# A change to a kernel

A Trainium2 kernel in Tile. Each change is traced through the code before it is run; then its result is given, and at the end why.

## The inputs

From the reference program:

~~~python
D_MODEL = 1024
BATCH = 1
SEQ = 128
DEPTH = 1
DEC_BATCH = 1
DEC_SEQ = 512
PAST_LEN = 128
GRID_W = 64
FFT_GROUPS = 4
FFT_GC = 128
FFT_W = FFT_GROUPS * FFT_GC
SGU_GROUPS = 4
SGU_GC = 128
SGU_W = SGU_GROUPS * SGU_GC
SGU_CHUNK = 128
GLA_H = 4
GLA_DK = 128
GLA_DV = 256
GLA_LR = 16
GLA_GATE_NORM = 16.0
GLA_CHUNK = 64
D_FF = 2816
N_BRANCH = 3
N_ADA = 6
LN_EPS = 1e-5
SPLITS = [FFT_W, SGU_W, SGU_W, GLA_H * GLA_DK, GLA_H * GLA_DK, GLA_H * GLA_DV, GLA_H * GLA_DV, 2 * GLA_LR, N_BRANCH * D_MODEL]
D_IN = sum(SPLITS)
kernel_name = "hybrid_fourier_sgu_gla_diffusion_step"
_first_inputs = setup_inputs
_narrow_inputs = setup_inputs
~~~

The reference program's inputs, by name, type and shape:

~~~text
x_prompt: float32 [1, 128, 1024]
x_sample: float32 [1, 512, 1024]
state_gla: float32 [1, 1, 2, 4, 128, 256]
c: float32 [1, 1024]
c_ctx: float32 [1024]
w_in: float32 [1, 1024, 7712]
b_merge: float32 [1, 3, 1024]
w_fft_out: float32 [1, 512, 1024]
sgu_g: float32 [1, 512]
sgu_ws: float32 [1, 4, 128, 128]
sgu_b: float32 [1, 4, 128]
w_sgu_out: float32 [1, 512, 1024]
gla_w2: float32 [1, 2, 16, 512]
gla_b: float32 [1, 2, 512]
gla_norm_g: float32 [1, 256]
w_gla_out: float32 [1, 1024, 1024]
w_o: float32 [1, 1024, 1024]
ln1_g: float32 [1, 1024]
ln1_b: float32 [1, 1024]
w_ada: float32 [1, 1024, 6144]
b_ada: float32 [1, 6144]
w_up: float32 [1, 1024, 5632]
w_dw: float32 [1, 3, 3, 2816]
b_dw: float32 [1, 2816]
w_down: float32 [1, 2816, 1024]
ln2_g: float32 [1, 1024]
ln2_b: float32 [1, 1024]
~~~

## The kernel

This version passes the check below. Parts that the changes do not touch are left out, as marked.

~~~python
import math
from contextlib import ExitStack
import numpy as np
import concourse.bass as bass
import concourse.tile as tile
from concourse import mybir
from concourse._compat import with_exitstack
F32 = mybir.dt.float32
F32R = mybir.dt.float32r
I32 = mybir.dt.int32
U32 = mybir.dt.uint32
AF = mybir.ActivationFunctionType
ALU = mybir.AluOpType
PSUM = bass.MemoryType.PSUM
P = 128
D = 1024
KT = D // P
TP = 128
TS = 512
T = TP + TS
NT = T // P
H = 4
DK = 128
DV = 256
LR = 16
CH = 64
DFF = 2816
NF = DFF // P
PARTS = [range(0, 6), range(6, 14), range(14, 22)]
N_CHUNKS = 152
VL = DV + 2 * LR
LAG = 12
HOOK = 2, 4
FFT_FILL = 8, 2
MANUAL3 = {mybir.EngineType.PE, mybir.EngineType.DVE, mybir.EngineType.Activation}
GRID_W = 64
GRID_H = TS // GRID_W
NFQ = 258
EPS = 1e-5
ALPHA = 2.0 ** 0.25
MAGIC = float(0x5F3759DF - 0x400000 - 0x40000000)
HALVES = ((0, 320), (320, 320))
TILES = ((0, 384), (384, 256))
C_A, C_U, C_SV, C_Q, C_K, C_V, C_R, C_LR, C_GM = 0, 512, 1024, 1536, 2048, 2560, 3584, 4608, 4640
PB_ADA, PB_MERGE, PB_GLAB, PB_GNORM, PB_SGUG, PB_BDW, PB_WDW = 0, 32, 56, 64, 66, 70, 92
N_PAR = PB_WDW + 9 * NF
CI_ID, CI_MF, CI_MB, CI_SB, CI_S2 = 0, 128, 256, 384, 640
N_CST = CI_S2 + 2
# ... lines 49 to 87 left out
def pack_params(w):
    def cols(v):
        v = v.reshape(-1)
        return v.reshape(v.size // P, P).T
    ba = w["b_ada"].reshape(6, D)
    gb = w["gla_b"].reshape(2, H, DK)
    return np.concatenate(
        [cols(ba[1]), cols(ba[0]), cols(ba[4]), cols(ba[3]), cols(w["b_merge"]), cols(gb),
         cols(w["gla_norm_g"]), cols(w["sgu_g"]), cols(w["b_dw"]), cols(w["w_dw"])],
        axis=1,
    )
# ... lines 99 to 102 left out
    same = (m // CH) == (l // CH)
# ... lines 104 to 122 left out
def layer_kernel(ctx, tc, wst, wada, par, cst, ftab, ttab, cond, x, state, sgub, wst_t, rows, bg, y, snew):
    nc = tc.nc
    V, A, PE = nc.vector, nc.scalar, nc.tensor
    plan = {}
    names = {"n": 0}
    def nm(s):
        names["n"] += 1
        return f"{s}_{names['n']}"
    cp = ctx.enter_context(tc.tile_pool(name="cp", bufs=1))
    strm = ctx.enter_context(tc.tile_pool(name="strm", bufs=2))
    hp = ctx.enter_context(tc.tile_pool(name="hp", bufs=16))
    gop = ctx.enter_context(tc.tile_pool(name="gop", bufs=16))
    mp = ctx.enter_context(tc.tile_pool(name="mp", bufs=8))
    pps = ctx.enter_context(tc.tile_pool(name="pps", bufs=2, space=PSUM))
    p1s = ctx.enter_context(tc.tile_pool(name="p1s", bufs=4, space=PSUM))
    def ppt(s="pp"):
        return pps.tile([P, 2, 512], F32, tag="pp", name=nm(s))
    def p1t(s="p1"):
        return p1s.tile([P, 512], F32, tag="p1", name=nm(s))
    def ht():
        return hp.tile([P, T], F32R, tag="h", name=nm("h"))
    def got(dt=F32R):
        return gop.tile([P, T], dt, tag="go", name=nm("go"))
    def mt():
        return mp.tile([P, T], F32, tag="m", name=nm("m"))
    def pv(pp):
        return pp[:, :, 0:320]
    def tv(t):
        return t.rearrange("p (a b) -> p a b", a=2)
    def low(out, src, hi):
        V.tensor_tensor(out, src, hi.bitcast(F32), op=ALU.subtract)
    def raw_chunk(src):
        r = strm.tile([P, 1024], F32, tag="raw", name=nm("raw"))
        nc.sync.dma_start(out=r, in_=src)
        return r
    def ada_chunk(pool, i):
        r = pool.tile([P, 4 * NFQ], F32, tag="rawa", bufs=2, name=nm("rawa"))
        nc.sync.dma_start(out=r[:, 0:1024], in_=wada[i])
        return r
    def raw_weights(*spec):
        i = plan.setdefault(spec, len(plan))
        return raw_chunk(wst[i])
    def chunk(*spec):
        return split(raw_weights(*spec))
    def split(r):
        wh = strm.tile([P, 1024], F32R, tag="wh", bufs=4, name=nm("wh"))
        wl = strm.tile([P, 1024], F32R, tag="wl", bufs=4, name=nm("wl"))
        A.copy(wh, r)
        low(wl, r, wh)
        return wh, wl
    def mm3(out, l, r, start, stop):
        PE.matmul(out, lhsT=l[0], rhs=r[0], start=start, stop=False)
        PE.matmul(out, lhsT=l[0], rhs=r[1], start=False, stop=False)
        PE.matmul(out, lhsT=l[1], rhs=r[0], start=False, stop=stop)
    def sl(pair, s):
        return pair[0][:, s], pair[1][:, s]
    def proj_cm(pp, w, acts, off=0):
        for _ in proj_steps(pp, w, acts, off):
            pass
    def proj_steps(pp, w, acts, off=0):
        n = len(acts)
        for o, (g0, gn) in zip((pp[:, 0], pp[:, 1]), HALVES):
            for k in range(n):
                mm3(o[:, 0:gn], sl(w, slice(off + k * P, off + (k + 1) * P)),
                    sl(acts[k], slice(g0, g0 + gn)), k == 0, k == n - 1)
                yield
    def proj_step(banks, w, acts, k):
        for o, (g0, gn) in zip(banks, HALVES):
            mm3(o[:, 0:gn], sl(w, slice(k * P, (k + 1) * P)), sl(acts[k], slice(g0, g0 + gn)),
                k == 0, k == KT - 1)
    def newton_steps(pool, var, n, pre, scale=1.0):
        hv = pool.tile([P, n], F32, tag=pre + "hv", name=nm(pre + "hv"))
        yy = pool.tile([P, n], F32, tag=pre + "y", name=nm(pre + "y"))
        tt = pool.tile([P, n], F32, tag=pre + "t", name=nm(pre + "t"))
# ... lines 197 to 211 left out
        return yy, steps()
    def newton(pool, var, n, pre, scale=1.0):
        yy, steps = newton_steps(pool, var, n, pre, scale)
        for _ in steps:
            pass
        return yy
    def weave(*streams):
        streams = [iter(s_) for s_ in streams]
        while streams:
            for s_ in list(streams):
                try:
                    f = next(s_)
                except StopIteration:
                    streams.remove(s_)
                    continue
                if f is not None:
                    f()
    def stats(pool, src, pre):
        n = src.shape[1] // 512
        st = pool.tile([P, n, 6], F32, tag=pre + "st", name=nm(pre + "st"))
        mv = pool.tile([P, 2], F32, tag=pre + "mv", name=nm(pre + "mv"))
        for i in range(n):
            V.bn_stats(st[:, i, :], src[:, i * 512:(i + 1) * 512])
        V.bn_aggr(mv, st.rearrange("p a b -> p (a b)"))
        return mv[:, 0:1], newton(pool, mv[:, 1:2], 1, pre)
    def bc(ap, n):
        return ap.to_broadcast(list(ap.shape[:-1]) + [n])
    cs_t = cp.tile([P, N_CST], F32, name="cst")
    par_t = cp.tile([P, N_PAR], F32, name="par")
    ident = cs_t[:, CI_ID:CI_ID + P]
# ... lines 242 to 244 left out
    selb = cp.tile([P, 256], F32R, name="selb")
    half = cp.tile([P, 26], F32, name="half")
    mod = cp.tile([P, 2, KT, 4], F32, name="mod")
    csil = cp.tile([P, KT, 32], F32, name="csil")
    Tz = [cp.tile([P, P], F32, name=f"tz{i}") for i in range(2)]
    Uz = [cp.tile([P, P], F32, name=f"uz{i}") for i in range(2)]
    def pcol(base, i):
        return par_t[:, base + i:base + i + 1]
    def ada_cm(pool, which, j, raws, pa=None):
# ... lines 254 to 261 left out
        part = pool.tile([P, 256], F32, tag="adap", bufs=2, name=nm("adap"))
        A.copy(part, pa[:, 0:256])
        def spread():
            pb = pa[:, 256:260]
            for i in range(2):
                PE.matmul(pb[:, 2 * i:2 * i + 2], lhsT=part[:, i * P:(i + 1) * P], rhs=sel2,
                          start=True, stop=True)
            V.tensor_scalar(mod[:, which, j, 0:2], pb[:, 0:2], pcol(PB_ADA, 16 * which + j), 1.0,
                            op0=ALU.add, op1=ALU.add)
            V.tensor_scalar(mod[:, which, j, 2:4], pb[:, 2:4], pcol(PB_ADA, 16 * which + 8 + j), None,
                            op0=ALU.add)
        return spread
    def ada_row(pool, out, which, n0):
        pas, parts = {}, {}
        def step(g, nh, load):
            if g == 0:
                pas[nh] = p1t("adar")
            pa = pas[nh]
            for i, r in enumerate(load(n0 + nh * 4 + g)):
                PE.matmul(pa[32 * g:32 * g + 32, :], lhsT=csil[:, 2 * g + i, :], rhs=r,
                          start=(i == 0), stop=(i == 1))
        def take(nh):
            parts[nh] = pool.tile([P, 512], F32, tag="adar", bufs=2, name=nm("adar"))
            if nh:
                V.tensor_copy(parts[nh], pas[nh])
            else:
                A.copy(parts[nh], pas[nh])
        def finish(nh):
            part = parts[nh]
            brow = pool.tile([2, 512], F32, tag="brow", bufs=1, name=nm("brow"))
            nc.sync.dma_start(out=brow, in_=bg[which, nh * 512:(nh + 1) * 512].partition_broadcast(2))
            hi = pool.tile([P, 512], F32R, tag="adah", bufs=1, name=nm("adah"))
            lo = pool.tile([P, 512], F32R, tag="adal", bufs=1, name=nm("adal"))
# ... lines 295 to 303 left out
    def ada_halves(r):
        return [r[:, i * 512:(i + 1) * 512] for i in range(2)]
    def ada_pair(i):
        pair = [mt()[:, 0:512] for _ in range(2)]
        for e, r in enumerate(pair):
            nc.sync.dma_start(out=r, in_=wada[i, :, e * 512:(e + 1) * 512])
        return pair
    def norm_stats(pool, a, sums, junk, pre):
        nmu = pool.tile([P, 1], F32, tag=pre + "nmu", name=nm(pre + "nmu"))
        ssq = pool.tile([P, 1], F32, tag=pre + "ssq", name=nm(pre + "ssq"))
        if len(sums) == 2:
            V.tensor_scalar(nmu, sums[0], sums[1], -1.0 / D, op0=ALU.add, op1=ALU.mult)
        else:
            V.tensor_scalar(nmu, sums[0], -1.0 / D, None, op0=ALU.mult)
        A.activation(junk, a, AF.Square, bias=nmu, accum_out=ssq)
        return nmu, newton(pool, ssq, 1, pre, 1.0 / D)
    def modulate(hi, tmp, src, which, k, cd, eng):
        sc = mod[:, which, k, cd:cd + 1]
        sh = mod[:, which, k, 2 + cd:3 + cd]
        A.activation(hi, src, AF.Identity, bias=sh, scale=sc)
        if eng is A:
            A.activation(tmp, src, AF.Identity, bias=sh, scale=sc)
        else:
            V.tensor_scalar(tmp, src, sc, sh, op0=ALU.mult, op1=ALU.add)
    A.preload_act_table_set("natural_log_exp_and_others")
    first = {}
    with tc.tile_pool(name="p0", bufs=1, reuse_waits="tile") as p0:
        xa = p0.tile([P, NT, D], F32, name="xa")
        cc = p0.tile([P, KT, 2], F32, name="cc")
        ce = p0.tile([P, KT, 2], F32, name="ce")
        zero = p0.tile([P, P], mybir.dt.bfloat16, name="zero")
        raws = {}
        def load_ada(k):
            for i in range(2):
                r = p0.tile([P, 1024], F32, tag="wa", bufs=6, name=nm("wa"))
                nc.sync.dma_start(out=r, in_=wada[2 * k + i])
                raws[k, i] = r
        def load_first(name, spec):
            r = raw_weights(*spec)
            wh = strm.tile([P, 1024], F32R, tag="wh", bufs=4, name=nm("wh"))
            wl = strm.tile([P, 1024], F32R, tag="wl", bufs=4, name=nm("wl"))
            first[name] = wh, wl
            fill[name] = r
# ... lines 347 to 369 left out
        def col(tag, n=1):
            return p0.tile([P, n], F32, name=nm(tag))
        def fill_h(name):
            A.copy(first[name][0], fill[name])
        def fill_l(name):
            low(first[name][1], fill[name], first[name][0])
        def turn_x(t):
            pp = ppt("xT")
            flat = pp.rearrange("p a b -> p (a b)")
            for k in range(KT):
                PE.transpose(flat[:, k * P:(k + 1) * P], xa[:, t, k * P:(k + 1) * P], ident)
            return flat
        def turn_halves(t):
            out = [p1t("xT"), p1t("xT")]
            for k in range(KT):
                PE.transpose(out[k // 4][:, (k % 4) * P:(k % 4 + 1) * P], xa[:, t, k * P:(k + 1) * P], ident)
            return out
        def warm(o, n):
            for _ in range(n):
                PE.matmul(o[:, 0:P], lhsT=zero, rhs=zero, start=True, stop=True)
        def make_h(k):
            tmp = p0.tile([P, T], F32, tag="htmp", bufs=2, name=nm("htmp"))
            hi, lo = ht(), ht()
            c = slice(k * P, (k + 1) * P)
            modulate(hi[:, 0:TP], tmp[:, 0:TP], xa[:, 0, c], 0, k, 0, V)
            v4 = lambda a: a[:, TP:].rearrange("p (t n) -> p t n", n=P)
            modulate(v4(hi), v4(tmp), xa[:, 1:NT, c], 0, k, 1, V)
            low(lo, tmp, hi)
            h.append((hi, lo))
        def bn(t):
            st = p0.tile([P, 2, 6], F32, name=nm("st"))
            mv = col("mv", 2)
            ops = [lambda i=i: V.bn_stats(st[:, i, :], xa[:, t, i * 512:(i + 1) * 512]) for i in range(2)]
            return mv, ops + [lambda: V.bn_aggr(mv, st.rearrange("p a b -> p (a b)"))]
        def sums(t):
            s_ = col("sum")
            junk = p0.tile([P, D], mybir.dt.bfloat16, tag="junk", bufs=1, name=nm("junk"))
            A.activation(junk, xa[:, t, :], AF.Identity, accum_out=s_)
            return s_, col("nmu"), col("var")
        def squares(t, s_, nmu, var):
            V.tensor_scalar(nmu, s_, -1.0 / (32 * D), None, op0=ALU.mult)
            junk = p0.tile([P, D], mybir.dt.bfloat16, tag="junk", bufs=1, name=nm("junk"))
            A.activation(junk, xa[:, t, :], AF.Square, bias=nmu, scale=1.0 / 32, accum_out=var)
        def apply_v(t, mu, rs):
            V.tensor_scalar(xa[:, t, :], xa[:, t, :], mu, rs, op0=ALU.subtract, op1=ALU.mult)
        def apply_a(t, nmu, rs):
            V.tensor_scalar(nmu, nmu, 32.0, rs, op0=ALU.mult, op1=ALU.mult)
            A.activation(xa[:, t, :], xa[:, t, :], AF.Identity, bias=nmu, scale=rs)
        ada = lambda k: ada_cm(p0, 0, k, [raws[k, i] for i in range(2)])
        with tc.manual_schedule(engines=MANUAL3):
            V.memset(zero, 0.0)
            V.memset(csil, 0.0)
            for i in range(2):
                V.memset(Tz[i], 0.0)
                V.memset(Uz[i], 0.0)
            wm = p1t("warm")
            warm(wm, 70)
            A.activation(ce, cc, AF.Exp, scale=-1.0)
            s1 = sums(1)
            mv0, ops = bn(0)
            weave(ops)
            r0, st = newton_steps(p0, mv0[:, 1:2], 1, "s0")
            weave(st, [lambda: V.tensor_scalar(ce, ce, 1.0, None, op0=ALU.add), lambda: V.reciprocal(ce, ce),
                       lambda: V.tensor_tensor(csil[:, :, 0:2], cc, ce, op=ALU.mult), None, None, None,
                       lambda: squares(1, *s1)])
            apply_v(0, mv0[:, 0:1], r0)
# ... lines 436 to 441 left out
            mv4, ops = bn(4)
            weave(st1, st2, [None, lambda: squares(3, *s3)] + ops)
            apply_a(1, s1[1], r1)
            A.copy(xa[:, 0, :], t0)
            warm(wm, 72)
            r3, st3 = newton_steps(p0, s3[2], 1, "s3")
# ... lines 448 to 450 left out
            t1 = turn_x(1)
            A.copy(xa[:, 1, :], t1)
            apply_a(3, s3[1], r3)
            apply_v(4, mv4[:, 0:1], r4)
# ... lines 455 to 463 left out
            fill_h("vl0")
            A.copy(xa[:, 3, :], t3)
            fill_l("vl0")
            make_h(0)
            qb = ppt("q")
            vlast = ppt("vl")
            vb = [p1t("vl") for _ in range(NT - 1)] + [vlast[:, 0]]
            ada = lambda k: ada_cm(p0, 0, k, [raws[k, i] for i in range(2)], vlast[:, 1])
            def v_step(k):
                w, c = first[f"vl{k // 3}"], k % 3 * VL
                for t in range(NT):
                    mm3(vb[t][:, 0:VL], sl(h[k], slice(t * P, (t + 1) * P)), sl(w, slice(c, c + VL)),
                        k == 0, k == KT - 1)
            def q_step(k):
                proj_step((qb[:, 0], qb[:, 1]), first["q"], h, k)
            def refill(name):
                fill_h(name)
                fill_l(name)
# ... lines 482 to 488 left out
            for k in range(1, KT):
# ... lines 490 to 498 left out
                if k == 5:
                    w2 = [got(), got()]
                    for d in range(2):
                        A.copy(w2[d][:, 0:512], rw2[:, d * 512:(d + 1) * 512])
                        V.tensor_tensor(w2[d][64:96, 0:512], rw2[64:96, d * 512:(d + 1) * 512],
                                        w2[d][64:96, 0:512].bitcast(F32), op=ALU.subtract)
                elif k == 6:
                    wk0 = chunk("cm", "w_in", C_K)
            lr3 = got(F32)
            for t in range(NT):
                o = lr3[:, t * 96:(t + 1) * 96].rearrange("p (r c) -> p r c", r=3)
                src = vb[t][:, DV:VL].rearrange("p (r c) -> p r c", r=1).to_broadcast([P, 3, 2 * LR])
                if t % 2:
                    V.tensor_copy(o, src)
                else:
                    A.copy(o, src)
            lrT = [vlast[0:96, 1, 0:512], vlast[0:96, 0, 320:448]]
            for t in range(NT):
                PE.transpose(lrT[t // 4][:, t % 4 * P:(t % 4 + 1) * P], lr3[:, t * 96:(t + 1) * 96], ident)
            lrs = got()
            for o, c in zip(lrT, (slice(0, 512), slice(512, T))):
                A.copy(lrs[0:96, c], o)
                V.tensor_tensor(lrs[32:64, c], o[32:64], lrs[32:64, c].bitcast(F32), op=ALU.subtract)
        V.tensor_copy(selb, cs_t[:, CI_SB:CI_SB + 256])
        V.tensor_scalar(half[:, 0:24], par_t[:, PB_MERGE:PB_MERGE + 24], 0.5, None, op0=ALU.mult)
        V.tensor_scalar(half[:, 24:26], par_t[:, PB_GNORM:PB_GNORM + 2], 0.5, None, op0=ALU.mult)
    m, opened = [], {}
    fill = []
    def more(n):
        while n and fill:
            try:
                next(fill[0])
                n -= 1
            except StopIteration:
                fill.pop(0)
    def run(g):
        for _ in g:
            pass
    def gate_steps(branch, j, pool=None):
        w = chunk("cm", "w_in", C_GM + branch * D + j * P)
        pp = ppt("gm")
        yield from proj_steps(pp, w, h)
        g = pool.tile([P, T], F32, tag="gate", bufs=3, name=nm("gate")) if pool else mt()
        A.activation(tv(g), pv(pp), AF.Tanh, bias=half[:, branch * 8 + j:branch * 8 + j + 1], scale=0.5)
        opened[branch, j] = g
    def gate(pool, branch, j):
        if (branch, j) not in opened:
            run(gate_steps(branch, j, pool))
        return opened.pop((branch, j))
    oT = []
    with tc.tile_pool(name="pg", bufs=1, reuse_waits="tile") as pg:
        sm = mt()
        V.memset(sm, 1.0)
        V.memset(sm.rearrange("p (c l) -> p c l", l=CH)[:, :, 0:1], 0.0)
        def tmp_t():
            return pg.tile([P, T], F32, tag="tmp", bufs=3, name=nm("tmp"))
        def c10(t):
            return t.rearrange("p (c l) -> p c l", l=CH)
        def c5(t):
            return t.rearrange("p (s c l) -> p s c l", c=2, l=CH)
        G, qs, ks, vs, sils, prep = {}, {}, {}, {}, {}, {}
        def gates(hd, dirs=range(2)):
            for d in dirs:
                if hd:
                    zs = [p1t("zg") for _ in HALVES]
                else:
                    zp = ppt("zg")
                    zs = [zp[:, 0], zp[:, 1]]
                c0 = hd * DK
                for z, (g0, gn) in zip(zs, HALVES):
                    PE.matmul(z[:, 0:gn], lhsT=w2[d][0:96, c0:c0 + DK], rhs=lrs[0:96, g0:g0 + gn],
                              start=True, stop=True)
                bias = pcol(PB_GLAB, d * H + hd)
                e, lmin, g_ = tmp_t(), tmp_t(), got(F32)
                views = [(z[:, 0:gn], e[:, g0:g0 + gn], lmin[:, g0:g0 + gn]) for z, (g0, gn) in zip(zs, HALVES)]
                if hd == 0:
                    views = [(pv(zp), tv(e), tv(lmin))]
                for z, e_, l_ in views:
                    A.activation(e_, z, AF.Abs, bias=bias)
                    V.tensor_scalar(l_, z, bias, 0.0, op0=ALU.add, op1=ALU.min)
                A.activation(e, e, AF.Exp, scale=-1.0)
                A.activation(e, e, AF.Ln, bias=1.0)
                V.tensor_tensor(lmin, lmin, e, op=ALU.subtract)
                if d == 0:
                    V.tensor_tensor_scan(g_, data0=sm, data1=lmin, initial=0.0, op0=ALU.mult, op1=ALU.add)
                else:
                    V.tensor_tensor_scan(g_[:, ::-1], data0=sm, data1=lmin[:, ::-1], initial=0.0,
                                         op0=ALU.mult, op1=ALU.add)
                G[hd, d] = g_
        def proj_qk(hd, which):
            c0, s_, store = ((C_Q, DK ** -0.5, qs), (C_K, 1.0, ks))[which]
            dst = pg.tile([P, T], F32, tag="qk"[which], bufs=2, name=nm("qk"))
            store[hd] = dst
            if hd == 0 and which == 0:
                A.mul(tv(dst), pv(qb), s_)
                return
            w = wk0 if hd == 0 else chunk("cm", "w_in", c0 + hd * DK)
            pp = ppt("qkp")
            yield from proj_steps(pp, w, h)
            A.mul(tv(dst), pv(pp), s_)
        wvs = {}
        def proj_v(hd, ts):
            if hd not in vs:
                wv = [chunk("tm", "w_in", C_V + hd * DV, DV, k0) for k0 in (0, 4)]
                wvs[hd] = [sl(wv[kk // 4], slice((kk % 4) * DV, (kk % 4 + 1) * DV)) for kk in range(KT)]
                vs[hd] = []
            wv, v = wvs[hd], vs[hd]
            pp = ppt("vp")
            for t in ts:
                o = pp[:, t % 2, 0:DV]
                for kk in range(KT):
                    mm3(o, sl(h[kk], slice(t * P, (t + 1) * P)), wv[kk], kk == 0, kk == KT - 1)
                    yield
                v.append(keep_v(t, o))
        def keep_v(t, o):
            vt = pg.tile([P, DV], F32, tag=f"v{t}", bufs=2, name=nm("v"))
            A.copy(vt, o)
            return vt
        def proj_r(hd, i):
            w = chunk("cm", "w_in", C_R + hd * DV + i * P)
            pp = ppt("rp")
            yield from proj_steps(pp, w, h)
            sr = pg.tile([P, T], F32, tag="silr", bufs=2, name=nm("silr"))
            A.activation(tv(sr), pv(pp), AF.Tanh, scale=0.5)
            V.scalar_tensor_tensor(tv(sr), tv(sr), 1.0, pv(pp), op0=ALU.add, op1=ALU.mult)
            sils[hd, i] = sr
        def prepare(hd):
            q, k = qs.pop(hd), ks.pop(hd)
            qx = pg.tile([P, NT, 6, CH], F32, tag="qx", name=nm("qx"))
            kx = mt()
            kg, kds, dec2 = [], [], []
            for d in range(2):
                g_ = G.pop((hd, d))
                last = c10(g_)[:, :, CH - 1:CH] if d == 0 else c10(g_)[:, :, 0:1]
                dl, eg, en = tmp_t(), tmp_t(), tmp_t()
                de = pg.tile([P, 2 * NT, 1], F32, tag="dec", bufs=4, name=nm("dec"))
                d2 = pg.tile([P, NT, 1], F32, tag="dec2", bufs=4, name=nm("dec2"))
                kd, kgd = mt(), mt()
                a_, b_ = (0, 1) if d == 0 else (1, 0)
                A.activation(de, last, AF.Exp, scale=1.0 / 16)
                V.tensor_tensor(c10(dl), bc(last, CH), c10(g_), op=ALU.subtract)
                A.activation(dl, dl, AF.Exp, scale=1.0 / 16)
                dv = de.rearrange("p (s c) o -> p s c o", c=2)
                V.tensor_tensor(c5(kd)[:, :, b_], c5(k)[:, :, b_], c5(dl)[:, :, b_], op=ALU.mult)
                V.tensor_tensor(c5(kx)[:, :, a_], c5(k)[:, :, a_], c5(dl)[:, :, a_], op=ALU.mult)
                V.tensor_tensor(c5(kd)[:, :, a_], c5(kx)[:, :, a_], bc(dv[:, :, b_], CH), op=ALU.mult)
                V.tensor_tensor(d2, dv[:, :, 0], dv[:, :, 1], op=ALU.mult)
                A.activation(en, g_, AF.Exp, scale=-1.0 / 16)
                V.tensor_tensor(kgd, k, en, op=ALU.mult)
                A.activation(eg, g_, AF.Exp, scale=1.0 / 16)
                b0, b1 = (0, 3) if d == 0 else (2, 5)
                V.tensor_tensor(qx[:, :, b0:b1 + 1:3, :], c5(q), c5(eg), op=ALU.mult)
                if d == 0:
                    V.tensor_tensor(qx[:, :, 1, :], qx[:, :, 3, :], bc(dv[:, :, 0], CH), op=ALU.mult)
                else:
                    V.tensor_tensor(qx[:, :, 4, :], qx[:, :, 2, :], bc(dv[:, :, 1], CH), op=ALU.mult)
                kg.append(kgd)
                kds.append(kd)
                dec2.append(d2)
            prep[hd] = qx, kx, kg, kds, dec2
        os2 = {}
        def attend(hd, hooks=()):
            hooks = dict(hooks)
            qx, kx, kg, kds, dec2 = prep.pop(hd)
            v = vs.pop(hd)
            S = [{}, {}]
            for d in range(2):
                s0 = pg.tile([P, DV], F32, tag=f"S{d}{1 if d == 0 else 4}", name=nm("S"))
# ... lines 667 to 669 left out
            def turn(s):
                p1 = p1t("kdTp")
                for d in range(2):
                    PE.transpose(p1[:, d * P:(d + 1) * P], kds[d][:, s * P:(s + 1) * P], ident)
                kdT[s] = pg.tile([P, 256], F32, tag="kdT", bufs=4, name=nm("kdT"))
                A.copy(kdT[s], p1[:, 0:256])
            def advance(d, s):
                p1 = p1t("dS")
                PE.matmul(p1[:, 0:DV], lhsT=kdT[s][:, d * P:(d + 1) * P], rhs=v[s], start=True, stop=True)
                if s == 0:
                    so = pg.tile([P, DV], F32, tag="jk", bufs=1, name=nm("so"))
                    A.copy(so, p1[:, 0:DV])
                    nc.sync.dma_start(out=snew[d, hd], in_=so)
                else:
                    n = s + 1 if d == 0 else s - 1
                    sn = pg.tile([P, DV], F32, tag=f"S{d}{n}", name=nm("S"))
                    V.scalar_tensor_tensor(sn, S[d][s], dec2[d][:, s], p1[:, 0:DV], op0=ALU.mult, op1=ALU.add)
                    S[d][n] = sn
            ats = {}
            def scores(s):
                p1 = p1t("Ap")
                c = slice(s * P, (s + 1) * P)
                PE.matmul(p1[:, 0:P], lhsT=kg[0][:, c], rhs=qx[:, s, 0:4:3, :], start=True, stop=True)
                PE.matmul(p1[:, P:2 * P], lhsT=kg[1][:, c], rhs=qx[:, s, 2:6:3, :], start=True, stop=True)
                PE.matmul(p1[:, 2 * P:3 * P], lhsT=kx[:, c], rhs=qx[:, s, 2:4, :], start=True, stop=True)
                tz, uz = Tz[s % 2], Uz[s % 2]
                V.copy_predicated(uz, mask_b, p1[:, P:2 * P])
                V.copy_predicated(tz, mask_f, p1[:, 0:P])
                A.copy(tz[0:64, 64:128], p1[0:64, 2 * P + 64:3 * P])
                A.copy(tz[64:128, 0:64], p1[64:128, 2 * P:2 * P + 64])
                at = pg.tile([P, P], F32, tag="at", bufs=2, name=nm("at"))
                V.tensor_tensor(at, tz, uz, op=ALU.add)
                ats[s] = at
            ms = pg.tile([P, NT], F32, tag="ms", bufs=2, name=nm("ms"))
            os_ = {}
            def output(s):
                po = p1t("op")
                PE.matmul(po[:, 0:DV], lhsT=ats[s], rhs=v[s], start=True, stop=(s == 0))
                if s:
                    PE.matmul(po[:, 0:DV], lhsT=qx[:, s, 0:2, :], rhs=S[0][s], start=False, stop=False)
                    PE.matmul(po[:, 0:DV], lhsT=qx[:, s, 4:6, :], rhs=S[1][s], start=False, stop=True)
                ot = pg.tile([P, DV], F32, tag=f"o{s}", name=nm("o"))
                V.tensor_copy(ot, po[:, 0:DV])
                jk = pg.tile([P, DV], F32, tag="jk", bufs=1, name=nm("jk"))
                A.activation(jk, po[:, 0:DV], AF.Square, scale=1.0 / 16, accum_out=ms[:, s:s + 1])
                os_[s] = ot
            def go(*ops):
                for f, *a_ in ops:
                    f(*a_)
                more(1)
                hooks["n"] = hooks.get("n", 0) + 1
                if hooks["n"] in hooks:
                    gates(*hooks[hooks["n"]])
                    more(1)
            go((turn, 1))
# ... lines 725 to 742 left out
        def finish(hd):
            os_, ms = os2.pop(hd)
            rs = newton(pg, ms, NT, "go")
            for s in range(NT):
                V.tensor_scalar(os_[s], os_[s], rs[:, s:s + 1], None, op0=ALU.mult)
            prs = [p1t("oTp") for _ in range(3)]
            for s in range(NT):
                for i in range(2):
                    o = prs[i][:, s * P:(s + 1) * P] if s < 4 else prs[2][:, i * P:(i + 1) * P]
                    PE.transpose(o, os_[s][:, i * P:(i + 1) * P], ident)
            for i in range(2):
                sr = sils.pop((hd, i))
                for o, c in ((prs[i], slice(0, 512)), (prs[2][:, i * P:(i + 1) * P], slice(512, T))):
                    V.scalar_tensor_tensor(sr[:, c], o, half[:, 24 + i:25 + i], sr[:, c],
                                           op0=ALU.mult, op1=ALU.mult)
                hi, lo = got(), got()
                A.copy(hi, sr)
                low(lo, sr, hi)
                oT.append((hi, lo))
        vs[0] = [keep_v(t, vb[t][:, 0:DV]) for t in range(NT)]
        run(proj_qk(0, 0))
        gates(0)
        run(proj_qk(0, 1))
        prepare(0)
        run(proj_qk(1, 0))
        run(proj_qk(1, 1))
        for hd in range(H):
            n = hd + 1
            if hd == 0:
                fill += [proj_r(0, 0), proj_r(0, 1)] + [proj_v(1, ts_) for ts_ in ((0, 1), (2, 3), (4,))]
            elif n < H:
                fill += [proj_qk(n, 0), proj_qk(n, 1)]
            else:
                fill += [gate_steps(2, j) for j in range(3)]
            with tc.manual_schedule(engines={mybir.EngineType.PE}):
                attend(hd, {HOOK[0]: (1, (0,)), HOOK[1]: (1, (1,))} if hd == 0 else {})
                while hd == 0 and len(fill) > 3:
                    more(1)
                more(LAG)
                finish(hd)
                more(200)
            if n < H:
                prepare(n)
                if hd:
                    for ts_ in ((0, 1), (2, 3), (4,)):
                        run(proj_v(n, ts_))
                if n + 1 < H:
                    gates(n + 1)
                run(proj_r(n, 0))
                run(proj_r(n, 1))
    def merge(g, pp, j):
        if len(m) <= j:
            m.append(g)
            V.scalar_tensor_tensor(tv(g), tv(g), 1.0, pv(pp), op0=ALU.add, op1=ALU.mult)
        else:
            V.scalar_tensor_tensor(tv(g), tv(g), 1.0, pv(pp), op0=ALU.add, op1=ALU.mult)
            V.tensor_tensor(m[j], m[j], g, op=ALU.add)
    with tc.tile_pool(name="pf", bufs=1, reuse_waits="tile") as pf:
        for j in range(KT):
            g = gate(None, 2, j)
            w = chunk("cm", "w_gla_out", j * P)
            pp = ppt()
            proj_cm(pp, w, oT)
            merge(g, pp, j)
        ft = pf.tile([P, 512], F32, name="ftab")
        nc.sync.dma_start(out=ft, in_=ftab)
        csh = pf.tile([P, 256], F32R, name="csh")
        csl = pf.tile([P, 256], F32R, name="csl")
        A.copy(csh, ft[:, 0:256])
        low(csl, ft[:, 0:256], csh)
        th, tl = [], []
        for i in range(2):
            r = pf.tile([P, 4 * NFQ], F32, tag="rawa", bufs=2, name=nm("ttr"))
            nc.sync.dma_start(out=r, in_=ttab[i])
            a = pf.tile([P, 4 * NFQ], F32R, name=f"tth{i}")
            b = pf.tile([P, 4 * NFQ], F32R, name=f"ttl{i}")
            A.copy(a, r)
            low(b, r, a)
            th.append(a)
            tl.append(b)
        af = []
        mixed = {}
        def mix_in(g):
            w = chunk("cm", "w_in", C_A + g * P)
            pp = ppt("fa")
            yield from proj_steps(pp, w, h)
            ah = pf.tile([P, T], F32R, tag="ah", bufs=1, name=nm("ah"))
            al = pf.tile([P, T], F32R, tag="al", bufs=1, name=nm("al"))
            A.copy(tv(ah), pv(pp))
            low(tv(al), pv(pp), tv(ah))
            mixed[g] = ah, al
        def channel_dft(g):
            pq = {}
            for t in (1, 2, 3, 4, 0):
                if t == 0:
                    more(1)
                p1 = p1t("pq")
                mm3(p1[:, 0:256], sl(mixed[g], slice(t * P, (t + 1) * P)), (csh, csl), True, True)
                if t == 0:
                    pr = pf.tile([P, 256], F32, tag="pq0", bufs=1, name=nm("pq0"))
                    A.copy(pr, p1[:, 0:256])
                    pq[t] = pr
                else:
                    ph = pf.tile([P, 256], F32R, tag=f"pqh{t}", bufs=1, name=nm("pqh"))
                    pl = pf.tile([P, 256], F32R, tag=f"pql{t}", bufs=1, name=nm("pql"))
                    A.copy(ph, p1[:, 0:256])
                    low(pl, p1[:, 0:256], ph)
                    pq[t] = ph, pl
            return pq
        def token_dft(pq):
            aft = pf.tile([P, T], F32, tag="aft", bufs=1, name=nm("aft"))
            uv = []
            for i in range(2):
                p1 = p1t("uv")
                for t in range(4):
                    c = slice(t * NFQ, (t + 1) * NFQ)
                    mm3(p1[:, 0:NFQ], sl(pq[1 + t], slice(i * P, (i + 1) * P)), (th[i][:, c], tl[i][:, c]),
                        t == 0, t == 3)
                uv.append(p1)
            p1 = p1t("up")
            for i in range(2):
                PE.matmul(p1[:, 0:P], lhsT=pq[0][:, i * P:(i + 1) * P], rhs=ft[:, 256 + i * P:256 + (i + 1) * P],
                          start=(i == 0), stop=(i == 1))
            us = pf.tile([P, NFQ], F32, tag="us", bufs=1, name=nm("us"))
            A.copy(us, uv[0][:, 0:NFQ])
            V.tensor_copy(aft[:, 0:TP], p1[:, 0:P])
            V.tensor_tensor(aft[:, TP:TP + 257], us[:, 0:257], uv[1][:, 0:257], op=ALU.subtract)
            V.tensor_tensor(aft[:, T - 1:TP + 256:-1], us[:, 1:256], uv[1][:, 1:256], op=ALU.add)
            hi, lo = got(), got()
            A.copy(hi, aft)
            low(lo, aft, hi)
            af.append((hi, lo))
        with tc.manual_schedule(engines={mybir.EngineType.PE}):
            run(mix_in(0))
            fill += [mix_in(g) for g in range(1, 4)] + [gate_steps(0, j, pf) for j in range(2)]
            for g in range(4):
# ... lines 879 to 881 left out
                token_dft(pq)
                while g < 3 and g + 1 not in mixed:
                    more(1)
            more(100)
        w2_ = None
        for j in range(KT):
            ada_cm(pf, 1, j, [ada_chunk(pf, 16 + 2 * j + i) for i in range(2)])()
# ... lines 889 to 895 left out
    def wide(*spec):
        r = raw_weights(*spec)
        out = []
        for nh in range(2):
            c = r[:, nh * 512:(nh + 1) * 512]
            hi, lo = got()[:, 0:512], got()[:, 0:512]
            A.copy(hi, c)
            low(lo, c, hi)
            out.append((hi, lo))
        return out
    def halves(w):
        return [sl(w, slice(i * 512, (i + 1) * 512)) for i in range(2)]
    def wo_wide(kk):
        wo[kk] = wide("tm", "w_o", 0, 1024, kk)
    def wo_chunk(kk):
        wo[kk] = halves(chunk("tm", "w_o", 0, 1024, kk))
    late = ctx.enter_context(tc.tile_pool(name="late", bufs=1, reuse_waits="tile"))
    g1 = late.tile([P, 2, D], F32, tag="g12", name="g1")
    ada_step, ada_take, ada_finish = ada_row(late, g1, 0, 32)
    with tc.tile_pool(name="psg", bufs=1, reuse_waits="tile") as pq_:
        wsT = pq_.tile([P, 4, P], F32, name="wsT")
        nc.sync.dma_start(out=wsT, in_=wst_t)
        sb_bc = pq_.tile([P, 4, P], F32, name="sbbc")
# ... lines 919 to 921 left out
        for t in range(NT):
# ... lines 923 to 927 left out
            vt = pq_.tile([P, 512], F32, tag=f"sv{t}", name=nm("sv"))
# ... lines 929 to 933 left out
        for g in range(4):
# ... lines 935 to 937 left out
            u = pq_.tile([P, T], F32, tag="u", bufs=2, name=nm("u"))
# ... lines 939 to 944 left out
            vm = pq_.tile([P, T], F32, tag="vm", bufs=2, name=nm("vm"))
# ... lines 946 to 971 left out
        V.scalar_tensor_tensor(lo, m[j], 0.5, hi.bitcast(F32), op0=ALU.mult, op1=ALU.subtract)
        mm_.append((hi, lo))
    accp = ctx.enter_context(tc.tile_pool(name="acc", bufs=1, reuse_waits="tile"))
    acc = [accp.tile([P, D], F32, name=f"acc{t}") for t in range(NT)]
# ... lines 976 to 979 left out
    with tc.tile_pool(name="pl", bufs=1, reuse_waits="tile") as pl:
        lng = pl.tile([P, D], F32, name="lng")
        lnb = pl.tile([P, D], F32, name="lnb")
# ... lines 983 to 985 left out
        def mix(t, order, part=range(KT)):
            if part[0] == 0:
                pp = ppt("wo")
                pso[t] = [pp[:, 0], pp[:, 1]]
            for n in part:
                kk = order[n]
                for nh in range(2):
                    mm3(pso[t][nh], sl(mm_[kk], slice(t * P, (t + 1) * P)), wo[kk][nh], n == 0, n == KT - 1)
        sums = {}
        def evac(t, part=range(2)):
            cd = 0 if t == 0 else 1
            if part[0] == 0:
                xt = pl.tile([P, D], F32, tag="xr", bufs=2, name=nm("xr"))
                nc.sync.dma_start(out=xt, in_=x[t * P:(t + 1) * P, :])
                sums[t] = pl.tile([P, 3], F32, tag="sums", bufs=3, name=nm("sums")), xt
# ... lines 1001 to 1007 left out
        def norm(t):
            a = acc[t]
            sm_, xt = sums[t]
            nm2 = pl.tile([P, 1], F32, tag="nm2", bufs=2, name=nm("nm2"))
            for pre in ("s1", "s2"):
                nmu = pl.tile([P, 1], F32, tag=pre + "nmu", bufs=2, name=nm(pre + "nmu"))
                ssq = pl.tile([P, 1], F32, tag=pre + "ssq", bufs=2, name=nm(pre + "ssq"))
# ... lines 1015 to 1031 left out
            for nh in range(2):
                if nh == 0 or t < 3:
                    A.activation(xn[t][nh][:, 0:512], a[:, nh * 512:(nh + 1) * 512], AF.Identity, bias=nm2, scale=rs)
                else:
                    V.tensor_scalar(xn[t][nh][:, 0:512], a[:, nh * 512:(nh + 1) * 512], nmu, rs,
                                    op0=ALU.add, op1=ALU.mult)
        def turn_xn(t0, t1, ks):
            n = (t1 - t0) * P
            p1 = p1t("xT2")
            for i, k in enumerate(ks):
                for t in range(t0, t1):
                    PE.transpose(p1[:, i * n + (t - t0) * P:i * n + (t - t0 + 1) * P],
                                 xn[t][k // 4][:, (k % 4) * P:(k % 4 + 1) * P], ident)
            return {k: p1[:, i * n:(i + 1) * n] for i, k in enumerate(ks)}
        def channel(t0, t1, k, src, eng):
            n = (t1 - t0) * P
            c = slice(t0 * P, t1 * P)
            if k == len(h2):
                h2.append((got(), got()))
            tmp = pl.tile([P, 256], F32, tag="htmp", bufs=4, name=nm("htmp"))
            hi, lo = h2[k]
            modulate(hi[:, c], tmp[:, 0:n], src[k], 1, k, 0 if t0 == 0 else 1, eng)
            low(lo[:, c], tmp[:, 0:n], hi[:, c])
        def open_up(j, i):
            w = chunk("cm", "w_up", i * DFF + j * P)
            if j == 0:
                pp = ppt("up")
                up[j, i] = w, [pp[:, 0], pp[:, 1]]
            else:
                up[j, i] = w, [p1t("up")]
        def land(j, i, gi):
            if (j, i) not in landed:
                landed[j, i] = mt()
            g0, gn = TILES[gi]
            A.copy(landed[j, i][:, g0:g0 + gn], up[j, i][1][gi][:, 0:gn])
        def first_up(gi, i, ks=range(KT), js=range(2)):
            g0, gn = TILES[gi]
            for k in ks:
                for j in js:
                    w, o = up[j, i]
                    mm3(o[gi][:, 0:gn], sl(w, slice(k * P, (k + 1) * P)),
                        sl(h2[k], slice(g0, g0 + gn)), k == 0, k == KT - 1)
# ... lines 1074 to 1085 left out
        with tc.manual_schedule(engines=MANUAL3):
# ... lines 1087 to 1114 left out
            g2 = late.tile([P, 2, D], F32, tag="g12", name="g2")
# ... lines 1116 to 1126 left out
            def last_channels(k):
                x3 = turn_xn(3, 5, (k, k + 1))
                for e in range(2):
                    channel(3, 5, k + e, x3, V if e else A)
# ... lines 1131 to 1144 left out
    with tc.tile_pool(name="pu", bufs=1, reuse_waits="tile") as pu:
        lng = pu.tile([P, D], F32, name="lng2")
        lnb = pu.tile([P, D], F32, name="lnb2")
# ... lines 1148 to 1163 left out
            def tap(r, c):
                return pcol(PB_WDW, (r * 3 + c) * NF + j)
# ... lines 1166 to 1186 left out
        def contract(pr, ws, t, c0, cn, first, accum=None):
# ... lines 1188 to 1195 left out
            ftmp = pu.tile([P, 512], F32, tag="ftmp", bufs=2, name=nm("ftmp"))
# ... lines 1197 to 1216 left out
        def finish(t, nmu, steps):
            a = acc[t]
            halves_ = [slice(i * 512, (i + 1) * 512) for i in range(2)]
            rs, st = steps
            weave(st, [None, None] + [
                lambda c=c: V.scalar_tensor_tensor(a[:, c], a[:, c], nmu, lng[:, c], op0=ALU.add, op1=ALU.mult)
                for c in halves_])
            for c in halves_:
                V.scalar_tensor_tensor(a[:, c], a[:, c], rs, lnb[:, c], op0=ALU.mult, op1=ALU.add)
                nc.sync.dma_start(out=y[t * P:(t + 1) * P, c], in_=a[:, c])
        def last_down(t, nh):
            if t < NT - 1:
                if nh == 0:
                    sums[t] = pu.tile([P, 2], F32, tag="sums", bufs=NT, name=nm("sums"))
# ... lines 1231 to 1234 left out
                junk = pu.tile([P, D], mybir.dt.bfloat16, tag="junk", bufs=1, name=nm("junk"))
                nmu = pu.tile([P, 1], F32, tag="nmu", bufs=2, name=nm("nmu"))
                ssq = pu.tile([P, 1], F32, tag="ssq", bufs=2, name=nm("ssq"))
# ... lines 1238 to 1241 left out
            if nh == 0:
                stat["st"] = pu.tile([P, 4, 6], F32, name="st4")
# ... lines 1244 to 1248 left out
            if nh:
                mv = pu.tile([P, 2], F32, name="mv4")
                nmu = pu.tile([P, 1], F32, tag="nmu", bufs=2, name=nm("nmu"))
# ... lines 1252 to 1258 left out
def kernel(**inputs):
# ... lines 1260 to 1283 left out
    for name, v in ins.items():
        v = np.ascontiguousarray(v)
        arrays[f"in_{name}"] = v
        args.append(nc.dram_tensor(f"in_{name}", v.shape, mybir.dt.from_np(v.dtype), kind="ExternalInput").ap())
    args.append(nc.dram_tensor("out_y", (T, D), F32, kind="ExternalOutput").ap())
    args.append(nc.dram_tensor("out_s", (2, H, DK, DV), F32, kind="ExternalOutput").ap())
# ... lines 1290 to 1296 left out
~~~

## The check

Each version is built for the chip and then run in the instruction-level simulator with its race detector on. The run must end, and the outputs must be finite and agree with the reference within bounds. A version can fail by a data race, a semaphore race, a deadlock, NaN or inf, wrong values, a read of memory that it has not written, or a refusal by the build. The simulator fills memory that was never written with NaN and refuses most reads of bytes that still belong to an earlier tile. Tile gives a tile its slot at its first write; tiles of one tag take their slots in the order in which the code first writes them, while other ready work may be reordered; a deadlock over slots is found when the kernel is built. The race detector takes semaphore waits and drains, with what follows from them, as order. Queue order serves between TensorE's matmuls and transposes, except in the row-tile case below; on another engine it does not order a compute instruction's write after an earlier compute instruction's read, whatever the distance. It also counts as data races, when nothing orders them, two engines on one PSUM bank and 32-partition quadrant, reads included; two matmuls from different row tiles of one tiling mode into one bank and quadrant; and two Pool instructions in which different Q7 cores both read or both write the same 16 partitions, the cores being counted from each operand's start partition. A wait on an engine's compute instruction covers its earlier compute instructions. Most reads of SBUF or PSUM bytes last written under another tensor's name are refused, padding included.

## Change 1, to the kernel above

~~~diff
--- before.py
+++ after.py
@@ -502,26 +502,15 @@
                         A.copy(w2[d][:, 0:512], rw2[:, d * 512:(d + 1) * 512])
                         V.tensor_tensor(w2[d][64:96, 0:512], rw2[64:96, d * 512:(d + 1) * 512],
                                         w2[d][64:96, 0:512].bitcast(F32), op=ALU.subtract)
+                elif k == 3:
+                    V.tensor_copy(selb, cs_t[:, CI_SB:CI_SB + 256])
+                    V.tensor_scalar(half[:, 0:24], par_t[:, PB_MERGE:PB_MERGE + 24], 0.5, None, op0=ALU.mult)
+                    V.tensor_scalar(half[:, 24:26], par_t[:, PB_GNORM:PB_GNORM + 2], 0.5, None, op0=ALU.mult)
+                    sm = mt()
+                    V.memset(sm, 1.0)
+                    V.memset(sm.rearrange("p (c l) -> p c l", l=CH)[:, :, 0:1], 0.0)
                 elif k == 6:
                     wk0 = chunk("cm", "w_in", C_K)
-            lr3 = got(F32)
-            for t in range(NT):
-                o = lr3[:, t * 96:(t + 1) * 96].rearrange("p (r c) -> p r c", r=3)
-                src = vb[t][:, DV:VL].rearrange("p (r c) -> p r c", r=1).to_broadcast([P, 3, 2 * LR])
-                if t % 2:
-                    V.tensor_copy(o, src)
-                else:
-                    A.copy(o, src)
-            lrT = [vlast[0:96, 1, 0:512], vlast[0:96, 0, 320:448]]
-            for t in range(NT):
-                PE.transpose(lrT[t // 4][:, t % 4 * P:(t % 4 + 1) * P], lr3[:, t * 96:(t + 1) * 96], ident)
-            lrs = got()
-            for o, c in zip(lrT, (slice(0, 512), slice(512, T))):
-                A.copy(lrs[0:96, c], o)
-                V.tensor_tensor(lrs[32:64, c], o[32:64], lrs[32:64, c].bitcast(F32), op=ALU.subtract)
-        V.tensor_copy(selb, cs_t[:, CI_SB:CI_SB + 256])
-        V.tensor_scalar(half[:, 0:24], par_t[:, PB_MERGE:PB_MERGE + 24], 0.5, None, op0=ALU.mult)
-        V.tensor_scalar(half[:, 24:26], par_t[:, PB_GNORM:PB_GNORM + 2], 0.5, None, op0=ALU.mult)
     m, opened = [], {}
     fill = []
     def more(n):
@@ -547,9 +536,6 @@
         return opened.pop((branch, j))
     oT = []
     with tc.tile_pool(name="pg", bufs=1, reuse_waits="tile") as pg:
-        sm = mt()
-        V.memset(sm, 1.0)
-        V.memset(sm.rearrange("p (c l) -> p c l", l=CH)[:, :, 0:1], 0.0)
         def tmp_t():
             return pg.tile([P, T], F32, tag="tmp", bufs=3, name=nm("tmp"))
         def c10(t):
@@ -557,45 +543,58 @@
         def c5(t):
             return t.rearrange("p (s c l) -> p s c l", c=2, l=CH)
         G, qs, ks, vs, sils, prep = {}, {}, {}, {}, {}, {}
+        def gate_chain(hd, d):
+            if hd or not d:
+                zs = [p1t("zg") for _ in HALVES]
+            else:
+                zp = ppt("zg")
+                zs = [zp[:, 0], zp[:, 1]]
+            c0 = hd * DK
+            for z, (g0, gn) in zip(zs, HALVES):
+                PE.matmul(z[:, 0:gn], lhsT=w2[d][0:96, c0:c0 + DK], rhs=lrs[0:96, g0:g0 + gn],
+                          start=True, stop=True)
+            yield
+            bias = pcol(PB_GLAB, d * H + hd)
+            e, lmin, g_ = tmp_t(), tmp_t(), got(F32)
+            views = [(z[:, 0:gn], e[:, g0:g0 + gn], lmin[:, g0:g0 + gn]) for z, (g0, gn) in zip(zs, HALVES)]
+            if d and not hd:
+                views = [(pv(zp), tv(e), tv(lmin))]
+            for z, e_, l_ in views:
+                A.activation(e_, z, AF.Abs, bias=bias)
+                V.tensor_scalar(l_, z, bias, 0.0, op0=ALU.add, op1=ALU.min)
+            yield
+            A.activation(e, e, AF.Exp, scale=-1.0)
+            A.activation(e, e, AF.Ln, bias=1.0)
+            V.tensor_tensor(lmin, lmin, e, op=ALU.subtract)
+            if d == 0:
+                V.tensor_tensor_scan(g_, data0=sm, data1=lmin, initial=0.0, op0=ALU.mult, op1=ALU.add)
+            else:
+                V.tensor_tensor_scan(g_[:, ::-1], data0=sm, data1=lmin[:, ::-1], initial=0.0,
+                                     op0=ALU.mult, op1=ALU.add)
+            G[hd, d] = g_
+            yield
         def gates(hd, dirs=range(2)):
             for d in dirs:
-                if hd:
-                    zs = [p1t("zg") for _ in HALVES]
-                else:
-                    zp = ppt("zg")
-                    zs = [zp[:, 0], zp[:, 1]]
-                c0 = hd * DK
-                for z, (g0, gn) in zip(zs, HALVES):
-                    PE.matmul(z[:, 0:gn], lhsT=w2[d][0:96, c0:c0 + DK], rhs=lrs[0:96, g0:g0 + gn],
-                              start=True, stop=True)
-                bias = pcol(PB_GLAB, d * H + hd)
-                e, lmin, g_ = tmp_t(), tmp_t(), got(F32)
-                views = [(z[:, 0:gn], e[:, g0:g0 + gn], lmin[:, g0:g0 + gn]) for z, (g0, gn) in zip(zs, HALVES)]
-                if hd == 0:
-                    views = [(pv(zp), tv(e), tv(lmin))]
-                for z, e_, l_ in views:
-                    A.activation(e_, z, AF.Abs, bias=bias)
-                    V.tensor_scalar(l_, z, bias, 0.0, op0=ALU.add, op1=ALU.min)
-                A.activation(e, e, AF.Exp, scale=-1.0)
-                A.activation(e, e, AF.Ln, bias=1.0)
-                V.tensor_tensor(lmin, lmin, e, op=ALU.subtract)
-                if d == 0:
-                    V.tensor_tensor_scan(g_, data0=sm, data1=lmin, initial=0.0, op0=ALU.mult, op1=ALU.add)
-                else:
-                    V.tensor_tensor_scan(g_[:, ::-1], data0=sm, data1=lmin[:, ::-1], initial=0.0,
-                                         op0=ALU.mult, op1=ALU.add)
-                G[hd, d] = g_
-        def proj_qk(hd, which):
-            c0, s_, store = ((C_Q, DK ** -0.5, qs), (C_K, 1.0, ks))[which]
+                run(gate_chain(hd, d))
+        def scaled(hd, which, banks):
+            s_, store = ((DK ** -0.5, qs), (1.0, ks))[which]
             dst = pg.tile([P, T], F32, tag="qk"[which], bufs=2, name=nm("qk"))
             store[hd] = dst
-            if hd == 0 and which == 0:
-                A.mul(tv(dst), pv(qb), s_)
-                return
-            w = wk0 if hd == 0 else chunk("cm", "w_in", c0 + hd * DK)
+            if isinstance(banks, tuple):
+                for o, (g0, gn) in zip(banks, HALVES):
+                    A.mul(dst[:, g0:g0 + gn], o[:, 0:gn], s_)
+            else:
+                A.mul(tv(dst), pv(banks), s_)
+        def proj_qk(hd, which, w=None):
+            if w is None:
+                w = chunk("cm", "w_in", (C_Q, C_K)[which] + hd * DK)
             pp = ppt("qkp")
             yield from proj_steps(pp, w, h)
-            A.mul(tv(dst), pv(pp), s_)
+            scaled(hd, which, pp)
+        def keep_v(t, o, copy):
+            vt = pg.tile([P, DV], F32, tag=f"v{t}", bufs=2, name=nm("v"))
+            copy(vt, o)
+            return vt
         wvs = {}
         def proj_v(hd, ts):
             if hd not in vs:
@@ -609,11 +608,7 @@
                 for kk in range(KT):
                     mm3(o, sl(h[kk], slice(t * P, (t + 1) * P)), wv[kk], kk == 0, kk == KT - 1)
                     yield
-                v.append(keep_v(t, o))
-        def keep_v(t, o):
-            vt = pg.tile([P, DV], F32, tag=f"v{t}", bufs=2, name=nm("v"))
-            A.copy(vt, o)
-            return vt
+                v.append(keep_v(t, o, A.copy))
         def proj_r(hd, i):
             w = chunk("cm", "w_in", C_R + hd * DV + i * P)
             pp = ppt("rp")
@@ -759,13 +754,43 @@
                 A.copy(hi, sr)
                 low(lo, sr, hi)
                 oT.append((hi, lo))
-        vs[0] = [keep_v(t, vb[t][:, 0:DV]) for t in range(NT)]
-        run(proj_qk(0, 0))
-        gates(0)
-        run(proj_qk(0, 1))
-        prepare(0)
-        run(proj_qk(1, 0))
-        run(proj_qk(1, 1))
+        with tc.manual_schedule(engines=MANUAL3):
+            lr3, lrs = got(F32), got()
+            lrT = [vlast[0:96, 1, 0:512], vlast[0:96, 0, 320:448]]
+            copies = [A.copy, V.tensor_copy]
+            for t in range(NT):
+                o = lr3[:, t * 96:(t + 1) * 96].rearrange("p (r c) -> p r c", r=3)
+                src = vb[t][:, DV:VL].rearrange("p (r c) -> p r c", r=1).to_broadcast([P, 3, 2 * LR])
+                copies[t % 2](o, src)
+            v0 = {t: keep_v(t, vb[t][:, 0:DV], copies[t % 2]) for t in range(2)}
+            for t in range(NT):
+                PE.transpose(lrT[t // 4][:, t % 4 * P:(t % 4 + 1) * P], lr3[:, t * 96:(t + 1) * 96], ident)
+            kb = p1t("k"), p1t("k")
+            for k in range(5):
+                proj_step(kb, wk0, h, k)
+            for o, c in zip(lrT, (slice(0, 512), slice(512, T))):
+                A.copy(lrs[0:96, c], o)
+                V.tensor_tensor(lrs[32:64, c], o[32:64], lrs[32:64, c].bitcast(F32), op=ALU.subtract)
+            for t in (2, 3):
+                v0[t] = keep_v(t, vb[t][:, 0:DV], copies[t % 2])
+            scaled(0, 0, qb)
+            v0[4] = keep_v(4, vb[4][:, 0:DV], V.tensor_copy)
+            vs[0] = [v0[t] for t in range(NT)]
+            wq1 = chunk("cm", "w_in", C_Q + DK)
+            chains = [gate_chain(0, d) for d in range(2)]
+            for k in range(5, KT):
+                if k < 7:
+                    next(chains[k - 5])
+                proj_step(kb, wk0, h, k)
+            next(chains[0])
+            next(chains[1])
+            next(chains[0])
+            scaled(0, 1, kb)
+            next(chains[1])
+            wk1 = chunk("cm", "w_in", C_K + DK)
+            prepare(0)
+            run(proj_qk(1, 0, wq1))
+            run(proj_qk(1, 1, wk1))
         for hd in range(H):
             n = hd + 1
             if hd == 0:
~~~

### Trace

1. The hunks in order.
 - Phase 0 loop: at `k == 3` the writes of `selb`, `half` and `sm` are added (`sm` takes an `mp` slot, tag `m`). The `lr3`/`lrT`/`lrs` block leaves the p0 schedule.
 - pg head: the old `sm` lines are removed.
 - `gates` is split into the generator `gate_chain` (three yields). Head 0, direction 0 now uses two `p1` banks, and direction 1 uses a `pp` pair. Tag `tmp` and tag `go` are touched.
 - `scaled` is split out of `proj_qk`, and accepts a tuple of banks. `proj_qk` takes an optional `w`.
 - `keep_v` takes `copy`, with tags `v0`..`v4`. `proj_v` passes `A.copy`.
 - The head-0 prologue becomes one `manual_schedule(engines=MANUAL3)` block covering PE, DVE and Activation. It holds `lr3`, `lrs`, `kb`, the two chains, `prepare(0)` and both head-1 projections.

2. Do the moved writes of `selb`, `half` and `sm` still precede their readers? Their sources are `cs_t` and `par_t`, whole-kernel constants. `sm` is first read in `V.tensor_tensor_scan(g_, data0=sm, ...)` in pg, and `half` in `finish` and `gate_steps`. All writes are at `k == 3` of a loop over 1..7, in program order before pg. `sm` comes from `mp`, which outlives p0, and the Python name is in the function's scope. The loads of the constants are in unprinted lines, but Tile orders tracked accesses. Nothing wrong here.

3. PSUM at entry to the new block: `qb` holds one `pp` slot, `vlast` the other, and `vb[0..3]` hold all four `p1` slots. That is 2×2 + 4 = 8 banks, so every new tile must wait for a release.
 `kb = p1t("k"), p1t("k")` needs two `p1` slots. The readers of `vb[0]` are the `lr3` copy and `keep_v(0)`, both on A; those of `vb[1]` are the same two on V. All four are issued before the first `proj_step(kb, wk0, h, k)`. Does any of these four depend on a later PE instruction? They need only finished accumulations, so the slots open. No cycle there.

4. `PE.transpose` writes into `vlast[0:96, 0, 320:448]`, in the bank where `vb[4]` holds columns 0:288. The PSUM page of the Trainium skill says that a `first_mm` write clears bits, not data, across the bank. `vb[4]` has no later matmul, so its data survive until `keep_v(4, ..., V.tensor_copy)`.
 Could A and V meet in that bank? `A.copy(lrs[0:96, c], o)` feeds `V.tensor_tensor(lrs[32:64, c], ...)`, which precedes `keep_v(4)` on V; the V read therefore follows the A read through that data dependence. Tile also serializes same-bank pairs of engines. This one closes.

5. Next `p1` and `pp` claims. At `k = 5`, `next(chains[0])` runs `zs = [p1t("zg") for _ in HALVES]`: the slots of `vb[2]` and `vb[3]`, whose last readers are `keep_v(2)` on A and `keep_v(3)` on V, already issued. At `k = 6`, `next(chains[1])` takes `ppt("zg")`: the slot of `qb`, last read by `scaled(0, 0, qb)`, already issued. PE operands: `lrs[0:96, ...]` written in both column ranges (0:512 and 512:640) before. PE can run to the end of the loop, `proj_step(kb, wk0, h, 7)`.

6. SBUF tag `tmp`: `pg.tile([P, T], F32, tag="tmp", bufs=3, ...)` is a context line, unchanged. Each chain allocates `e, lmin` after its first yield, so two chains need four if both are open. How far do they overlap? The calls by hand:
 - loop `k = 5`: chain 0, matmuls, first yield.
 - loop `k = 6`: chain 1, matmuls, first yield.
 - `next(chains[0])`: `e0, lmin0`; two halves of `A.activation(e_, z, AF.Abs, ...)` and `V.tensor_scalar(l_, z, ...)`; second yield.
 - `next(chains[1])`: `e1, lmin1`; one Abs on A, one `V.tensor_scalar` on V; second yield.
 - `next(chains[0])`: Exp and Ln on `e0`, then `V.tensor_tensor(lmin, lmin, e, op=ALU.subtract)` and the scan reading `lmin0`.
 So the last reads of `e0` and `lmin0` come after the first writes of `e1` and `lmin1`.

7. Slots at first write: `e0` gets slot 0 (A), `lmin0` slot 1 (V), `e1` slot 2 (A). `lmin1` finds none and must wait until one of the three is released.
 - `e0` is released after `V.tensor_tensor(lmin0, lmin0, e0)`.
 - `lmin0` is released after chain 0's scan, also on V.
 - `e1` is released after chain 1's subtract, which itself needs `lmin1`.
 Every candidate release hangs on a V instruction written after `V.tensor_scalar(lmin1, ...)`.

8. Could the scheduler move chain 0's subtract forward on V? Outside a manual block other ready work may be reordered. Here the whole stretch lies inside `with tc.manual_schedule(engines=MANUAL3)`, and `MANUAL3` names `mybir.EngineType.DVE`; the code uses that block to keep the written order on those engines. V's order is then: min of `lmin0` (twice), min of `lmin1`, subtract for chain 0. The second item waits for the third, and the third is behind it. The A side does not help: Exp and Ln on `e0` can run, but they release nothing, because V still has to read `e0`.
 Would swapping which of `e1` and `lmin1` is written first change it? The fourth tile of the tag then is `e1` on A, in front of A's Exp of `e0`, and the subtract needs that Exp; the cycle stands through A instead.

9. Did the old code avoid this by its own lines? Its `gates` finished direction 0, scan included, before it called `tmp_t()` for direction 1, so two of three slots were live. `prepare` takes `dl, eg, en`, exactly three per direction. The new interleaving is the first place with four.

10. Remaining places. `wq1 = chunk(...)` and `wk1` use `wh`/`wl` with four slots; the phase-0 weights are consumed by PE work already issued, and `wk0` stays live until `k = 7`. The `plan` order of specs remains K0, Q1, K1, as before. `go`: `lr3` then `lrs`, the same first-write order. `scaled(0, 1, kb)` reads both banks after `stop` at `k = 7`, with widths 320 and 320 matching `HALVES`. `V.tensor_copy` from a PSUM bank into SBUF in `keep_v` is legal for VectorE. No second fault appears.

11. Weighing. Values, banks and operands hold up in the printed lines. The slot wait on `tmp` is certain wherever DVE keeps written order: four live tiles over three slots, with all releases behind the waiting instruction on its own queue. A slot deadlock is found when the kernel is built, before any simulated value. The forecast is that the build reports a deadlock at `lmin` of chain 1; the small remaining doubt is how strictly the manual block pins V.

Verdict before the run: it deadlocks (chance of passing: 5 in 100).

### Result

The version deadlocked.

~~~text
DeadlockException: Deadlock detected!
Tile S_293_1836 (needed by I-1837, InstDMACopy from kernel.py::662) is waiting for a slot of tag 'S01' of pool 'pg' (bufs=1); all of that tag's slots are held by S_159_1160.
Tile S_294_1838 (needed by I-1839, InstDMACopy from kernel.py::662) is waiting for a slot of tag 'S14' of pool 'pg' (bufs=1); all of that tag's slots are held by S_160_1162.
Tile raw_220_1374 (needed by I-1375, InstDMACopy from kernel.py::156) is waiting for a slot of tag 'raw' of pool 'strm' (bufs=2); all of that tag's slots are held by raw_136_1009, raw_164_1170.
Tile tmp_133_994 (needed by I-997, InstTensorScalarPtr from kernel.py::564) is waiting for a slot of tag 'tmp' of pool 'pg' (bufs=3); all of that tag's slots are held by tmp_129_986, tmp_130_987, tmp_132_993.
Tile qkp_157_1106 (needed by I-1107, InstMatmult from kernel.py::174) is waiting for a slot of tag 'pp' of pool 'pps' (bufs=2); all of that tag's slots are held by qkp_155_1055, zg_128_971.
If the tiles on a line above must be live at the same time, raise bufs= for their tag or give some of them another tag.
  line 1315, in kernel: with tile.TileContext(nc) as tc:
~~~

## Trying a fix

Steps 6 to 8 found it: `tmp_133_994` is chain 1's `lmin`, wanted by the `V.tensor_scalar` I-997, while `tmp_129_986`, `tmp_130_987` and `tmp_132_993` are `e0`, `lmin0` and `e1`. Chain 0's closing DVE work has to precede chain 1's claims; no more SBUF is then needed.

~~~diff
--- before.py
+++ after.py
@@ -784,6 +784,6 @@
                 proj_step(kb, wk0, h, k)
             next(chains[0])
+            next(chains[0])
             next(chains[1])
-            next(chains[0])
             scaled(0, 1, kb)
             next(chains[1])
~~~

Chain 0's subtract and scan now stand on DVE before `lmin1`; `e1` takes the third slot and `lmin1` the one that `e0` frees. `prepare(0)` then needs three slots per direction, each released by earlier work. PE order, PSUM claims and the K projection between the gate matmuls stay. The other waits in the message look like followers; a second fault inside the wider manual block remains possible. Chance of passing: 87 in 100.

The patched version passed the check.

The run confirms that the reordered calls build and pass, though not on a chip, and the check found no second fault. The patch cures the fault. It gives up having chain 1's Abs and min work written ahead of chain 0's Exp, Ln, subtract and scan. "has to precede chain 1's claims" is too wide: `e1` had a free third slot, so only the claim of `lmin1` had to follow chain 0's subtract.

## Why change 1 failed

A tile holds its slot until its last access, so a claim on a full tag deadlocks if it stands ahead, in a kept engine order, of every instruction that could release one of the tag's slots. The slot count comes from the message and `bufs=3`; the kept order is read from `tc.manual_schedule(engines=MANUAL3)` and borne out by the runs. Before the change, `gates` ran each direction to its scan before the next called `tmp_t()`.

On a chip. The build stops while the instructions are being ordered, so no program exists and nothing reaches a chip.

The trace in hindsight. Steps 6 to 8 decided it, and they hold. Step 8 rested on a reading of `tc.manual_schedule` as fixing vector order, and step 11 kept that as its doubt; the deadlock, and the pass once the calls were reordered, support the reading. Steps 3 to 5 on PSUM and step 10 on the other tags are supported by the patched version, which keeps those lines. Step 2 leaned on unprinted loads of the constants. The swapped first-write order considered in step 8 was not run.

To carry over. When a change interleaves chains of work under a manual schedule, count the tiles of each tag live at once against `bufs`. Where a claim finds the tag full, check that some release can run without the waiting instruction, through data and kept engine order alike.
